# A change to a kernel

A Trainium2 kernel in raw Bass. Each change is traced through the code before it is run; then its result is given, and at the end why.

## The inputs

From the reference program:

~~~python
D_MODEL = 1024
BATCH = 1
SEQ = 512
DEPTH = 1
HG_WIDTH = D_MODEL // 2
HG_HEAD_DIM = 128
HG_HEADS = HG_WIDTH // HG_HEAD_DIM
ML_WIDTH = D_MODEL - HG_WIDTH
ML_V_DIM = 128
ML_HEADS = ML_WIDTH // ML_V_DIM
ML_QK_DIM = ML_V_DIM // 2
D_MIX = HG_WIDTH + ML_WIDTH
CONV_WIDTH = 4
D_FF = 2816
CHUNK = 64
EPS = 1e-6
SPLIT_SIZES = (HG_WIDTH, HG_WIDTH, HG_WIDTH, HG_WIDTH,
               ML_HEADS * ML_QK_DIM, ML_HEADS * ML_QK_DIM,
               ML_WIDTH, ML_WIDTH,
               ML_HEADS, ML_HEADS)
D_IN = 4 * HG_WIDTH + 2 * ML_HEADS * ML_QK_DIM + 2 * ML_WIDTH + 2 * ML_HEADS
PLE_DIM = 256
FFN_RES_WEIGHT = 0.5
NORM_EPS = 1e-6
Q_BLOCK = 128
MLA_HEADS = 8
MLA_NOPE = 64
MLA_ROPE = 32
MLA_QK = MLA_NOPE + MLA_ROPE
MLA_V = 64
Q_LORA = 384
KV_LORA = 256
ROPE_BASE = 10000.0
SB_HEADS = 8
SB_HEAD_DIM = 64
SB_WIDTH = SB_HEADS * SB_HEAD_DIM
MLA_WIDTH = MLA_HEADS * MLA_V
COL_CQ = Q_LORA
COL_CKV = KV_LORA
COL_KROPE = MLA_ROPE
COL_SB = 3 * SB_WIDTH
def setup_inputs(seed=0):
    out = dict(first_inputs(seed))
    for name, value in second_inputs(seed + 1).items():
        if name != "x":
            out[name + "_2"] = value
    return out
def setup_inputs(seed=0):
    import zlib
    import numpy as np
    out = dict(_drawn_inputs(seed))
    spreads = {}
    factors = {'conv_b': 4.801,
     'ffn1_norm_2': 8.0,
     'mix_norm_2': 8.0,
     'q_latent_norm_2': 8.0,
     'kv_latent_norm_2': 8.0,
     'q_head_norm_2': 8.0,
     'k_head_norm_2': 8.0,
     'ffn2_norm_2': 23.198,
     'ple_norm_2': 64.0,
     'p_2': 2.772,
     'w_ple_gate_2': 4.148,
     'w_ple_proj_2': 2.77}
    for name, (base, spread) in spreads.items():
        noise = np.random.default_rng([zlib.crc32(name.encode()), seed]).standard_normal(out[name].shape)
        drawn = base * np.exp(spread * noise) if base else spread * noise
        out[name] = __import__('jax').numpy.asarray(drawn.astype(out[name].dtype))
    for name, factor in factors.items():
        out[name] = (out[name] * factor).astype(out[name].dtype)
    return out
~~~

## The kernel

This version passes the check below. Parts that the changes do not touch are left out, as marked.

~~~python
import numpy as np
import concourse.bass as bass
from concourse import mybir
from concourse.alu_op_type import AluOpType as ALU
F32 = mybir.dt.float32
F32R = mybir.dt.float32r
I32 = mybir.dt.int32
U32 = mybir.dt.uint32
BF16 = mybir.dt.bfloat16
ACT = mybir.ActivationFunctionType
AX = mybir.AxisListType
P = 128
T = 512
NT = T // P
D = 1024
KD = D // P
DFF = 2816
KF = DFF // P
# ... lines 19 to 25 left out
AH = 8
NOPE, ROPE, QK, HV = 64, 32, 96, 64
KCQ, KCKV = 3, 2
HALF = KF // 2
# ... lines 30 to 33 left out
LEVELS = (1, 2, 4, 8, 16, 32)
# ... lines 35 to 47 left out
CAUSAL = [(i, i * P, P, i * P) for i in range(NT)] + [(0, P, 3 * P, T), (2, 3 * P, P, T + 3 * P), (1, 2 * P, 2 * P, 2 * T)]
N_CAUSAL = 2 * T + 2 * P
def causal_column(i, j):
    if i == j:
        return i * P
    return next(c + j * P - t0 for (n, t0, w, c) in CAUSAL[NT:] if n == i)
SUMMED = [(T, P, 0, 1), (T + P, 2 * T, P, 2), (T + P, 2 * P, T + P, 2), (T + 2 * P, 3 * P, 0, 2),
          (2 * T, 2 * P, T + P, 2), (2 * T + P, 3 * P, 0, 1)]
ROWS = [(3, 0), (2, T), (0, T + 3 * P), (1, 2 * T)]
GATE_AT = 18
LATENT_AT = KF - 2 * (KCQ + KCKV)
# ... lines 59 to 62 left out
CHUNKS = ([("ffn1_in", i) for i in range(2 * KF)] + [("ffn1_out", i) for i in range(KF)]
          + [("mix_in", i) for i in MIX_ORDER] + [("mix_out", i) for i in range(KD)]
          + [("ffn2_in", i) for i in range(2 * KF)] + [("ffn2_out", i) for i in range(KF)]
          + [("ffn3_in", i) for i in range(2 * KF)] + [("ffn3_out", i) for i in range(KF)]
          + [("proj_in", i) for i in range(34)] + [("q_up", i) for i in range(2)] + [("kv_up", i) for i in range(2)]
          + [("branch", i) for i in range(KD)] + [("proj_out", i) for i in range(KD)]
          + [("ffn4_in", i) for i in range(2 * KF)] + [("ffn4_out", i) for i in range(KF)]
          + [("embed", i) for i in range(10)])
NUMBER = {c: n for n, c in enumerate(CHUNKS)}
NORM = {name: n + 1 for n, name in enumerate(("hg", "ml", "ql", "kl", "heads"))}
SPREAD = {name: n + 1 for n, name in enumerate(
    [f"hg{h}" for h in range(HEADS)] + [f"ml{h}" for h in range(HEADS)] + [f"key{h}" for h in range(AH)])}
# ... lines 75 to 81 left out
LAST_OUT = [("ffn1_out", KF - 1), ("mix_out", KD - 1), ("ffn2_out", KF - 1), ("ffn3_out", KF - 1), ("proj_out", KD - 1),
            ("ffn4_out", KF - 1)]
OUT_FACTOR = (0.5, 1.0, 0.5, 0.5, 1.0, 0.5)
class Box:
    def __init__(self, nc, a, out):
# ... lines 87 to 100 left out
        self.split_sums = [place(f"split_sums{s}", N_CAUSAL, F32R, at + (s - PAIR) * 2 * SLOT * 4) for s in range(PAIR)]
# ... lines 102 to 108 left out
        self.diag = place("diag", NT * P, F32, at); at += NT * P * 4
        self.uhi = place("u_hi", KD * T, F32R, at)
        self.ulo = place("u_lo", KD * T, F32R, at + KD * T * 4)
        self.uf = place("u_f32", 2 * KD * T, F32, at)
        at += 2 * KD * T * 4
        self.hhi = place("hidden_hi", KF * T, F32R, at)
        self.hlo = place("hidden_lo", KF * T, F32R, at + KF * T * 4)
        self.big = place("work", 2 * KF * T, F32, at)
        self.psum = nc.alloc_psum_tensor("psum", [P, 8 * T], F32)
        self.ps = [self.psum[:, b * T:(b + 1) * T] for b in range(8)]
        self.y_ss, self.y_r, self.x_ss, self.x_r = (self.misc[:, NT * n:NT * (n + 1)] for n in range(4))
        self.eps = self.misc[:, 252:253], self.misc[:, 253:254]
        sem = nc.alloc_semaphore
        self.first_loaded, self.consts_loaded = sem("first_loaded"), sem("consts_loaded")
        self.x_loaded = [sem(f"x{t}_loaded") for t in range(NT)]
        self.bias_loaded, self.positions_loaded = sem("bias_loaded"), sem("positions_loaded")
        self.gains_loaded, self.p_loaded, self.stored = sem("gains_loaded"), sem("p_loaded"), sem("stored")
        self.w_landed = [sem(f"w_landed{s}") for s in range(RAW)]
        self.w_split, self.w_used = sem("w_split"), sem("w_used")
        self.post_loaded, self.y_ready, self.y_squared, self.y_root = sem("post_loaded"), sem("y_ready"), sem("y_squared"), sem("y_root")
        self.t_done, self.x_updated, self.x_squared, self.x_root = sem("t_done"), sem("x_updated"), sem("x_squared"), sem("x_root")
        self.eps_set, self.x_inv, self.y_inv = sem("eps_set"), sem("x_inv"), sem("y_inv")
        self.x_diag, self.x_turned, self.u_hi, self.u_lo = sem("x_diag"), sem("x_turned"), sem("u_hi_done"), sem("u_lo_done")
        self.norm_var, self.norm_root, self.norm_inv = sem("norm_var"), sem("norm_root"), sem("norm_inv")
        self.diag_done, self.spread_done = sem("diag_done"), sem("spread_done")
        self.silu_done, self.multiplied = sem("silu_done"), sem("multiplied")
        self.hid_hi, self.hid_lo = sem("hid_hi"), sem("hid_lo")
        self.proj_scaled = sem("proj_scaled")
        self.pair_hi, self.pair_lo = sem("pair_hi"), sem("pair_lo")
        self.qf_taken, self.filled, self.gates_taken = sem("qf_taken"), sem("filled"), sem("gates_taken")
        self.lb_step, self.lb_exp, self.k_done, self.logf_done = sem("lb_step"), sem("lb_exp"), sem("k_done"), sem("logf_done")
        self.s_zero, self.g_done, self.ends_done = sem("s_zero"), sem("g_done"), sem("ends_done")
        self.expo_in, self.expo, self.level_mul = sem("expo_in"), sem("expo"), sem("level_mul")
        self.scored, self.kept = sem("scored"), sem("kept")
        self.turned, self.turned_copied = sem("turned"), sem("turned_copied")
        self.kv_done, self.state_done = sem("kv_done"), sem("state_done")
        self.hd_out, self.hd_copied, self.hd_sq, self.hd_summed = sem("hd_out"), sem("hd_copied"), sem("hd_sq"), sem("hd_summed")
        self.hd_normed, self.hd_gated = sem("hd_normed"), sem("hd_gated")
        self.conv_step, self.conv_silu = sem("conv_step"), sem("conv_silu")
        self.seq_dve, self.seq_act, self.rows_turned, self.cols_done = sem("seq_dve"), sem("seq_act"), sem("rows_turned"), sem("cols_done")
        self.m_spread, self.decay_in, self.decayed = sem("m_spread"), sem("decay_in"), sem("decayed")
        self.qk_product, self.weighed, self.masked, self.den_done = sem("qk_product"), sem("weighed"), sem("masked"), sem("den_done")
        self.den_step = sem("den_step")
        self.rope_step, self.rope_tables = sem("rope_step"), sem("rope_tables")
        self.lat_sq, self.lat_summed, self.lat_scaled = sem("lat_sq"), sem("lat_summed"), sem("lat_scaled")
        self.lat_hi, self.lat_lo, self.gate_sig = sem("lat_hi"), sem("lat_lo"), sem("gate_sig")
        self.k_sq, self.kr_sq, self.krot_scaled = sem("k_sq"), sem("kr_sq"), sem("krot_scaled")
        self.rot_done, self.rot_sin, self.rot_added = sem("rot_done"), sem("rot_sin"), sem("rot_added")
        self.up_done, self.q_sq, self.q_scaled, self.q_summed = sem("up_done"), sem("q_sq"), sem("q_scaled"), sem("q_summed")
        self.v_raw, self.k_scaled, self.k_rope, self.k_summed = sem("v_raw"), sem("k_scaled"), sem("k_rope"), sem("k_summed")
        self.v_turned, self.v_copied = sem("v_turned"), sem("v_copied")
# ... lines 160 to 162 left out
        self.z_added, self.z_weights, self.z_values, self.z_out = sem("z_added"), sem("z_weights"), sem("z_values"), sem("z_out")
        self.logits_done, self.row_max, self.neg_max = sem("logits_done"), sem("row_max"), sem("neg_max")
        self.probs_done, self.rs_inv, self.divided = sem("probs_done"), sem("rs_inv"), sem("divided")
        self.p_turned, self.p_copied, self.o_values, self.o_out = sem("p_turned"), sem("p_copied"), sem("o_values"), sem("o_out")
# ... lines 167 to 175 left out
    def B(self, n):
        return self.big[:, n * 4 * T:(n + 1) * 4 * T]
# ... lines 178 to 180 left out
def tile(t, i):
    return t[:, i * T:(i + 1) * T]
# ... lines 183 to 188 left out
def out_tile(k, i):
    return k.psum[:, OUT_BANK[i] * T:(OUT_BANK[i] + 2) * T]
# ... lines 191 to 200 left out
def turned_pair(k, p, t):
    return k.psum[:, TURN_BANK[p] * T + 2 * t * P:TURN_BANK[p] * T + 2 * (t + 1) * P]
def pair_of(u, t, p):
    return u[:, t * T + 2 * p * P:t * T + 2 * (p + 1) * P]
def wait_filled(k, eng, tile_number):
    behind = FILL[:FILL.index(tile_number) + 1]
# ... lines 207 to 211 left out
def sync_program(k):
    sp = k.nc.sync
    for n, (name, i) in enumerate(CHUNKS):
        src = k.a[name][i]
        if n >= RAW:
            sp.wait_ge(k.w_split, 2 * (n - RAW + 1))
        sp.dma_start(k.raw[n % RAW][:, 0:src.shape[-1]], src).then_inc(k.w_landed[n % RAW], 16)
    for n in range(2 * NT):
        h, i = n // NT, n % NT
        c = i * D + h * T
        sp.wait_ge(k.x_final, n + 1)
        sp.dma_start(k.out[:, c:c + T], k.x[:, c:c + T]).then_inc(k.stored, 16)
    sp.wait_ge(k.stored, 16 * 2 * NT)
def pool_split(k, n):
    pool = k.nc.gpsimd
    name, i = CHUNKS[n]
    cols = k.a[name][i].shape[-1]
    raw, hi, lo = k.raw[n % RAW][:, 0:cols], k.hi[n % PAIR][:, 0:cols], k.lo[n % PAIR][:, 0:cols]
    pool.wait_ge(k.w_landed[n % RAW], 16 * (n // RAW + 1))
    if n >= PAIR:
        pool.wait_ge(k.w_used, n - PAIR + 1)
# ... lines 233 to 243 stand in the diff
    pe.matmul(out, hi[:, cols], xhi, start=first, stop=False)
    pe.matmul(out, lo[:, cols], xhi, start=False, stop=False)
    return pe.matmul(out, hi[:, cols], xlo, start=False, stop=last)
def pe_dense(k, name, i, bank):
    pe = k.nc.tensor
    n, hi, lo = k.pair(name, i)
    pe.wait_ge(k.w_split, 2 * n + 2)
    for t in range(KD):
        m = mm3(pe, k.ps[bank], hi, lo, slice(t * P, (t + 1) * P), tile(k.uhi, t), tile(k.ulo, t), t == 0, t == KD - 1)
    m.then_inc(k.w_used, 1)
def pe_dense_half(k, s, name, i, bank, p):
    pe = k.nc.tensor
    n, hi, lo = k.pair(name, i)
    pe.wait_ge(k.w_split, 2 * n + 2)
    if p == 0:
        pe.wait_ge(k.u_lo, 2 * KD * s + 3 + i % 2)
    for place, t in enumerate(FEATURES):
        pe.wait_ge(k.u_lo, 2 * KD * s + KD * p + place + 1)
        m = mm3(pe, k.ps[bank][:, 2 * p * P:2 * (p + 1) * P], hi, lo, slice(t * P, (t + 1) * P),
                pair_of(k.uhi, t, p), pair_of(k.ulo, t, p), place == 0, place == KD - 1)
    if p:
        m.then_inc(k.w_used, 1)
def pe_turn_tile(k, s, i):
# ... lines 267 to 270 left out
    for t in range(KD):
        c = TURN_BANK[i // 2] * T + (2 * t + i % 2) * P
        m = pe.matmul(k.psum[:, c:c + P], x_tile(k, i)[:, t * P:(t + 1) * P], k.diag[:, i * P:(i + 1) * P], start=True, stop=True)
# ... lines 274 to 283 left out
def pe_out_tile(k, i, kk, hi, lo, xhi, xlo, h, last):
    pe = k.nc.tensor
    bank, tokens, cols = k.ps[OUT_BANK[i] + h], slice(kk * T + i * P, kk * T + (i + 1) * P), slice(h * T, (h + 1) * T)
    pe.matmul(bank, xhi[:, tokens], hi[:, cols], start=kk == 0, stop=False)
    pe.matmul(bank, xhi[:, tokens], lo[:, cols], start=False, stop=False)
    return pe.matmul(bank, xlo[:, tokens], hi[:, cols], start=False, stop=last)
def pe_out(k, st, name, count, xhi, xlo, ready, free, order):
    pe = k.nc.tensor
    for kk in range(count - TAIL):
        n, hi, lo = k.pair(name, kk)
        pe.wait_ge(k.w_split, 2 * n + 2)
        ready(kk)
        for i in order if kk == 0 else range(NT):
            if kk == 0:
                free(i)
            for h in range(2):
                m = pe_out_tile(k, i, kk, hi, lo, xhi, xlo, h, False)
# ... lines 301 to 303 left out
    for step, (i, part) in enumerate(steps):
        for kk in part:
            n, hi, lo = k.pair(name, kk)
            if step in (0, 2):
                pe.wait_ge(k.w_split, 2 * n + 2)
                ready(kk)
            for h in range(2):
                m = pe_out_tile(k, i, kk, hi, lo, xhi, xlo, h, kk == count - 1)
# ... lines 312 to 315 left out
def pe_spread(k, name, out, diag, rows=P):
    pe = k.nc.tensor
    pe.wait_ge(k.diag_done, SPREAD[name])
    pe.matmul(out, k.cst(C_ONE, rows), diag[:, :], start=True, stop=True).then_inc(k.spread_done, 1)
def pe_ffn(k, f, s):
    pe = k.nc.tensor
    pe_enter(k, s, FFN_IN[f])
    for c in range(2, 2 * KF):
# ... lines 324 to 326 left out
    def ready(kk):
        pe.wait_ge(k.hid_lo, KF * f + kk + 1)
    def free(i):
        if i < 2:
            pe_wait_taken(k, f, 2 * KF - 3 + 2 * i)
    pe_out(k, s, FFN_OUT[f], KF, k.hhi, k.hlo, ready, free, (2, 3, 0, 1))
def pe_wait_taken(k, f, c):
    if c % 2:
        k.nc.tensor.wait_ge(k.multiplied, KF * f + c // 2 + 1)
    else:
        k.nc.tensor.wait_ge(k.silu_done, KF * f + c // 2 + 1)
def pe_turn(k, src, dst_bank, n):
    pe = k.nc.tensor
    for q in range(n):
        m = pe.transpose(k.psum[:, dst_bank * T + q * P:dst_bank * T + (q + 1) * P], src[:, q * P:(q + 1) * P], k.cst(C_ID))
    m.then_inc(k.turned, 1)
def pe_causal_values(pe, out, v, w):
    blocks = sorted(CAUSAL, key=lambda x: (x[0], x[1]))
    for n, (i, t0, width, c) in enumerate(blocks):
        m = pe.matmul(out[:, t0:t0 + width], v(i), w[:, c:c + width], start=n == 0, stop=n == len(blocks) - 1, skip_group_check=True)
    return m
def pe_gated_mixer(k):
# ... lines 349 to 366 left out
    for n in range(len(LEVELS) + 1):
# ... lines 368 to 376 left out
        for s in range(4 * NT):
            c = slice(s * P, (s + 1) * P)
            m = pe.matmul(k.psum[:, c], w[:, c], w[:, c] if n else k.cst(C_ONE), start=True, stop=True)
        m.then_inc(k.scored, 1)
    last = len(LEVELS)
    pe.wait_ge(k.level_mul, last + 2)
    pe.wait_ge(k.kept, last + 1)
    pe_turn(k, work[(last + 1) % 3], 0, 4 * NT)
# ... lines 385 to 400 left out
    qe = work[(last + 2) % 3]
    pe.wait_ge(k.level_mul, last + 3)
# ... lines 403 to 425 left out
    pe.wait_ge(k.norm_var, NORM["hg"])
    for n, row in ((0, w), (1, z)):
        for i in range(NT):
            c = 32 + (n * NT + i) * HEADS
            m = pe.transpose(k.ps[6][:, c:c + HEADS], row[:, i * P:(i + 1) * P], k.const[0:HEADS, C_ID:C_ID + HEADS])
# ... lines 431 to 433 left out
    def decays(h):
# ... lines 435 to 450 left out
        for (i, t0, n, c) in CAUSAL:
            m = pe.matmul(k.psum[:, b0 * T + c:b0 * T + c + n], kh[:, i * P:(i + 1) * P], qh[:, t0:t0 + n], start=True, stop=True)
# ... lines 453 to 455 left out
    for h in range(HEADS):
# ... lines 457 to 459 left out
        pe_causal_values(pe, k.ps[b0], lambda i: v[:, (h * NT + i) * P:(h * NT + i + 1) * P], E).then_inc(k.hd_out, 1)
# ... lines 461 to 479 left out
    def ready(kk):
        pe.wait_ge(k.pair_lo, kk + 1)
# ... lines 482 to 484 left out
    pe_out(k, 1, "mix_out", KD, k.uhi, k.ulo, ready, free, range(NT))
# ... lines 486 to 494 left out
def state(k, c, h):
    return k.big[:, ((c - 1) * HEADS + h) * P:((c - 1) * HEADS + h + 1) * P]
def gate_rows(k):
    return tuple(tile(k.uf, n)[0:HEADS, :] for n in (KD + 4, 5, KD + 5))
LAT_HI = lambda k, t: tile(k.hlo, LATENT_AT + t)
LAT_LO = lambda k, t: tile(k.hlo, LATENT_AT + KCQ + KCKV + t)
# ... lines 501 to 541 left out
def pe_make_heads(k):
# ... lines 543 to 568 left out
    pe_turn(k, k.big[:, 14 * T:18 * T], 0, 4 * NT)
    def finish_k(h):
        ks, vt = k.sc[2 + h % 2], tile(k.big, 4 + h % 2)
# ... lines 572 to 578 left out
            pe.wait_ge(k.v_copied, h - 1)
        for i in range(NT):
            m = pe.transpose(k.ps[7 - 2 * (h % 2)][:, i * HV:(i + 1) * HV], vt[NOPE:P, i * P:(i + 1) * P], k.const[NOPE:P, C_ID + NOPE:C_ID + P])
        m.then_inc(k.v_turned, 1)
    for h in range(AH):
        if h >= 2:
            pe.wait_ge(k.k_scaled, h - 1)
        else:
            pe.wait_ge(k.turned_copied, 4)
        pe_up(k, "kv_up", h, P, KCKV, KCQ)
        if h:
            finish_k(h - 1)
    finish_k(AH - 1)
def half(h):
    return slice(h % 2 * HV, (h % 2 + 1) * HV)
class Heads:
    def __init__(self, k):
        row = lambda t, n: t[:, n * N_CAUSAL:(n + 1) * N_CAUSAL]
        self.Q = [tile(k.uf, h) for h in range(AH)]
# ... lines 598 to 604 stand in the diff
        self.mx, self.nb, self.rs = (k.misc[:, c:c + AH * NT] for c in (96, 130, 162))
        r = k.misc[:, 32:32 + 2 * AH * NT]
        self.r, self.rq, self.rk = r, r[:, 0:AH * NT], r[:, AH * NT:2 * AH * NT]
        self.diag = [tile(k.big, KF + LATENT_AT + n) for n in (3, 4)]
        masks = k.sc[5][:, :].bitcast(BF16)
# ... lines 610 to 617 stand in the diff
    def stick_logits(h):
        if h:
            pe.wait_ge(k.probs_done, h)
        else:
            pe.wait_ge(k.masks_done, 6)
            pe.wait_ge(k.k_scaled, AH)
        for i, t0, n, c in CAUSAL:
            m = pe.matmul(k.psum[:, A0 + c:A0 + c + n], H.sk[h // 2][half(h), i * P:(i + 1) * P], H.sq[h // 2][half(h), t0:t0 + n], start=True, stop=True)
        m.then_inc(k.z_logits, 1)
    def stick_sums(h):
        first = {}
        def add(c, n, lhs, rhs):
            b = c // T
            m = pe.matmul(k.psum[:, B0 + c:B0 + c + n], lhs, rhs, start=b not in first, stop=True, skip_group_check=b in first)
            first[b] = True
            return m
        if h:
            pe.wait_ge(k.p_copied, h)
        else:
            pe.wait_ge(k.key_scaled, AH)
            pe.wait_ge(k.v_copied, AH)
        for part, ready in ((H.soft_hi, k.soft_hi), (H.soft_lo, k.soft_lo)):
            pe.wait_ge(ready, h + 1)
            for c in range(0, N_CAUSAL, T):
                n = min(T, N_CAUSAL - c)
                add(c, n, H.nsuf, part[:, c:c + n])
            for c, first_from, step, blocks in SUMMED:
                if step == 0:
                    rhs = part[:, first_from:first_from + P].unsqueeze(1).broadcast_to([P, blocks, P])
                elif step == P:
                    rhs = part[:, first_from:first_from + blocks * P]
                else:
                    rhs = part.rearrange("p (b t) -> p b t", t=step)[:, :, first_from:first_from + P]
                add(c, blocks * P, H.none, rhs)
        m = add(0, T, H.id16, H.nge16.unsqueeze(1).broadcast_to([P, NT, P]))
        m.then_inc(k.soft_summed, 1)
    def logits(h):
        pe.wait_ge(k.z_copied, h + 1)
        pe.wait_ge(k.key_scaled, h + 1)
        for i, c in ROWS:
# ... lines 658 to 664 stand in the diff
        for i, c in ROWS:
            for j in range(i + 1):
# ... lines 667 to 686 stand in the diff
        pe_spread(k, f"key{h}", k.ps[4 + h % 2], H.diag[h % 2])
    pe.wait_ge(k.v_copied, AH)
    for h in range(AH):
        stick_logits(h)
        if h:
            stick_sums(h - 1)
        else:
            spread_key(0)
            spread_key(1)
# ... lines 696 to 710 stand in the diff
        n, hi, lo = k.pair("branch", j)
        pe.wait_ge(k.w_split, 2 * n + 2)
        b = 2 * (j % 2)
        if j >= 2:
# ... lines 715 to 721 stand in the diff
                    pe.wait_ge(k.pair_hi, KD + PAIRS.index(kk) + 1)
                    pe.wait_ge(k.pair_lo, KD + PAIRS.index(kk) + 1)
                m = mm3(pe, k.ps[b + part], hi, lo, slice(kk * P, (kk + 1) * P), tile(k.uhi, kk), tile(k.ulo, kk), t == 0, t == 3)
        m.then_inc(k.w_used, 1)
    def ready(kk):
        pe.wait_ge(k.merge_lo, kk + 1)
    def free(i):
        if i == 0:
            pe.wait_ge(k.p_copied, AH)
        elif i == 1:
            pe.wait_ge(k.z_out, AH)
            pe.wait_ge(k.o_out, AH)
        else:
            pe.wait_ge(k.merge_dve, 3 * (4 + i) + 2)
    pe_out(k, 4, "proj_out", KD, k.hhi, k.hlo[:, LO_AT * T:], ready, free, (0, 1, 2, 3))
GATE_BANK, PROJ_BANK = (4, 5, 6, 7), (0, 1, 2, 3)
def pe_embed(k):
    pe = k.nc.tensor
    def gate(h, c, tiles):
        n, hi, lo = k.pair("embed", 5 * h + c)
        pe.wait_ge(k.w_split, 2 * n + 2)
        for i in tiles:
            if h and c == 0:
                pe.wait_ge(k.e_sig, i + 1)
            for q in range(2):
                t = 2 * c + q
                tokens, cols = slice(t * T + i * P, t * T + (i + 1) * P), slice(q * T, (q + 1) * T)
                if h == 0:
                    pe.wait_ge(k.u_lo, 2 * KD * 6 + KD * (i // 2) + FEATURES.index(t) + 1)
                bank = k.ps[GATE_BANK[i]]
                pe.matmul(bank, k.uhi[:, tokens], hi[:, cols], start=t == 0, stop=False)
                pe.matmul(bank, k.uhi[:, tokens], lo[:, cols], start=False, stop=False)
                m = pe.matmul(bank, k.ulo[:, tokens], hi[:, cols], start=False, stop=t == KD - 1)
# ... lines 755 to 804 left out
def act_root(k, name, t):
    act = k.nc.scalar
    act.wait_ge(k.norm_var, NORM[name])
# ... lines 808 to 820 left out
def act_hi(k, s, p, places=range(KD)):
    act = k.nc.scalar
    for n in places:
# ... lines 824 to 828 left out
        act.activation(pair_of(k.uhi, t, p), turned_pair(k, p, t), ACT.Copy, scale=pre_gain(k, s, t)).then_inc(k.u_hi, 1)
# ... lines 830 to 860 left out
def act_ffn(k, f, s):
# ... lines 862 to 868 left out
    for i in range(KF):
        sg, hm = k.sc[1 + i % 2][:, :], k.sc[3 + i % 2][:, :]
        act.wait_ge(k.w_used, NUMBER[FFN_IN[f], 2 * i] + 1)
        if i >= 2:
            act.wait_ge(k.multiplied, KF * f + i - 1)
        act.activation(sg, k.ps[CHUNK_BANK[2 * i % 4]], ACT.Silu).then_inc(k.silu_done, 1)
        act.wait_ge(k.multiplied, KF * f + i + 1)
        act.copy(tile(k.hhi, i), hm).then_inc(k.hid_hi, 1)
    if f == 3:
        act.wait_ge(k.hid_hi, KF * (f + 1))
        act.wait_ge(k.hid_lo, KF * (f + 1))
        act.dma_start(k.scf[:, 3 * T:5 * T], k.a["p"]).then_inc(k.p_loaded, 16)
    act_out(k, s)
def act_gated_mixer(k):
    act = k.nc.scalar
    H, m = HEADS, k.misc
# ... lines 885 to 888 left out
    last = len(LEVELS)
    for i in range(8):
        act.wait_ge(k.w_used, NUMBER["mix_in", i] + 1)
        act.activation(tile(k.big, i), k.ps[CHUNK_BANK[i % 4]], ACT.Silu if i < 4 else ACT.Sigmoid).then_inc(k.qf_taken, 1)
    def take(tiles, function):
        for i in tiles:
            act.wait_ge(k.w_used, NUMBER["mix_in", i] + 1)
            act.activation(tile(k.big, i), k.ps[4 + FILL.index(i) % 4], function).then_inc(k.gates_taken, 1)
# ... lines 897 to 901 left out
    def exponents(n):
        w = work[n % 3]
        if n == last + 1:
            act.activation(m[:, 64:64 + H * NC], G.rearrange("p (c t) -> p c t", t=CH)[:, :, CH - 1], ACT.Exp).then_inc(k.ends_done, 1)
        if n <= last + 1:
# ... lines 907 to 915 left out
    for n in range(last + 1):
# ... lines 917 to 921 left out
    act.wait_ge(k.turned, 1)
    act.copy(k.B(9), k.psum[:, 0:4 * T]).then_inc(k.turned_copied, 1)
    act.wait_ge(k.turned, 2)
    act.wait_ge(k.level_mul, last + 2)
    act.copy(k.B(8), k.psum[:, 0:4 * T]).then_inc(k.turned_copied, 1)
# ... lines 927 to 948 left out
    act.wait_ge(k.turned, 3)
    act.copy(k.B(9), k.psum[:, 0:4 * T]).then_inc(k.turned_copied, 1)
# ... lines 951 to 953 left out
    def decayed(h):
        E = pair[h % 2][:, 0:N_CAUSAL]
# ... lines 956 to 959 left out
    for h in range(H):
        squares(H + h, tile(k.B(7), h))
        act.wait_ge(k.hd_gated, h + 1)
        act.copy(tile(k.uhi, h), tile(k.B(0), h)).then_inc(k.pair_hi, 1)
# ... lines 964 to 968 left out
    for h in range(H):
        act.wait_ge(k.hd_gated, H + h + 1)
        act.copy(tile(k.uhi, H + h), tile(k.B(2), h)).then_inc(k.pair_hi, 1)
    act_out(k, 1)
def act_attention_mixer(k):
# ... lines 974 to 979 left out
    def latent_squares(first, count):
        for n in range(count):
# ... lines 982 to 986 left out
            act.activation(k.sc[1 + n % 2][:, :], tile(k.big, first + n), ACT.Square).then_inc(k.lat_sq, 1)
    def latent_hi(t):
        act.wait_ge(k.lat_scaled, t + 1)
        act.copy(LAT_HI(k, t), tile(k.big, t)).then_inc(k.lat_hi, 1)
    def gate(i):
        act.wait_ge(k.w_used, NUMBER["proj_in", i] + 1)
        act.activation(tile(k.big, i), k.ps[CHUNK_BANK[i % 4]], ACT.Sigmoid).then_inc(k.gate_sig, 1)
# ... lines 994 to 1014 left out
def act_make_heads(k):
    act = k.nc.scalar
    act.dma_start(k.misc[0:QK, 128:130], k.a["head_gains"]).then_inc(k.gains_loaded, 16)
    kr, krot = tile(k.big, KCQ + KCKV)[ROPE_ROWS, :], k.sc[4]
# ... lines 1019 to 1028 left out
    act.wait_ge(k.turned, 4)
    act.copy(k.big[:, 14 * T:18 * T], k.psum[:, 0:4 * T]).then_inc(k.turned_copied, 1)
    for h in range(AH):
        ks, vt = k.sc[2 + h % 2], tile(k.big, 4 + h % 2)
# ... lines 1033 to 1042 left out
    act_root(k, "heads", k.misc[:, 32:32 + 2 * AH * NT])
def act_attend(k):
    act, H = k.nc.scalar, Heads(k)
    def stick_logits(h):
        s, zh = H.soft[h % 2], H.z[h % 2]
        act.wait_ge(k.z_logits, h + 1)
        if h >= 2:
            act.wait_ge(k.z_values, h - 1)
        act.copy(zh, k.psum[:, 0:N_CAUSAL]).then_inc(k.z_copied, 1)
        act.wait_ge(k.z_copied, h + 1)
        if h >= 2:
            act.wait_ge(k.soft_lo, h - 1)
        elif h == 0:
            act.wait_ge(k.k_summed, AH)
        act.activation(s, zh, ACT.Abs).then_inc(k.z_act, 1)
        act.wait_ge(k.z_act, 3 * h + 1)
        act.activation(s, s, ACT.Exp, scale=-1.0).then_inc(k.z_act, 1)
    def exponents(h):
        act.wait_ge(k.neg_max, h + 1)
        if h:
            act.wait_ge(k.p_turned, h)
        for n, (i, c) in enumerate(ROWS):
            x = h * NT + i
            a = act.activation(H.probs[:, c:c + (i + 1) * P], k.psum[:, c:c + (i + 1) * P], ACT.Exp,
                               bias=H.nb[:, x:x + 1], scale=H.rq[:, x:x + 1], accum_out=H.rs[:, x:x + 1])
        a.then_inc(k.probs_done, 1)
    def weigh(h):
        zh = H.z[h % 2]
        act.wait_ge(k.z_added, h + 1)
# ... lines 1072 to 1079 stand in the diff
        s = H.soft[h % 2]
        stick_logits(h)
        if h:
            weigh(h - 1)
        act.wait_ge(k.z_act, 3 * h + 2)
        act.activation(s, s, ACT.Ln, bias=1.0).then_inc(k.z_act, 1)
        exponents(h)
        act.wait_ge(k.soft_dve, 2 * (h + 1))
# ... lines 1088 to 1096 stand in the diff
    at = k.scf[:, 3 * T:5 * T]
    for t in range(2):
        act.copy(tile(k.hhi, t), tile(at, t)).then_inc(k.p_hi, 1)
    for h in range(2):
        for i in range(NT):
            if i < NT - 1:
                act.wait_ge(k.e_gate, 3 * h + i + 1)
            else:
                act.wait_ge(k.w_used, NUMBER["embed", 5 * h + 3] + 1)
            if h:
                act.wait_ge(k.x_final, i + 1)
            act.activation(e_buffer(k, i), k.ps[GATE_BANK[i]], ACT.Sigmoid).then_inc(k.e_sig, 1)
def e_buffer(k, i):
    return k.sc[(1, 2, 5, 6)[i]][:, :]
def scalar_program(k):
    act_load(k)
    act_ffn(k, 0, 0)
    act_gated_mixer(k)
    act_ffn(k, 1, 2)
# ... lines 1116 to 1120 left out
def dve_norm(k, name, dst, src, n):
    dve = k.nc.vector
    dve.tensor_scalar(dst, src, 1.0 / n, EPS, ALU.mult, ALU.add).then_inc(k.norm_var, 1)
    dve.wait_ge(k.norm_root, NORM[name])
    dve.reciprocal(dst, dst).then_inc(k.norm_inv, 1)
def dve_diag(k, name, cols, diag):
    d3 = diag[:, :].rearrange("p (i t) -> p i t", i=NT)
    ident = k.cst(C_ID).unsqueeze(1).broadcast_to([P, NT, P])
    k.nc.vector.tensor_tensor(d3, ident, cols.unsqueeze(2).broadcast_to([P, NT, P]), ALU.mult).then_inc(k.diag_done, 1)
def dve_root_x(k, s, i):
# ... lines 1131 to 1135 left out
    dve.tensor_scalar(k.diag[:, i * P:(i + 1) * P], k.cst(C_ID), r, None, ALU.mult).then_inc(k.x_diag, 1)
def dve_lo(k, s, p, places=range(KD)):
    dve = k.nc.vector
    for n in places:
        t = FEATURES[n]
        dve.wait_ge(k.u_hi, 2 * KD * s + KD * p + n + 1)
        dve.scalar_tensor_tensor(out=pair_of(k.ulo, t, p), in0=turned_pair(k, p, t), scalar=pre_gain(k, s, t),
                                 in1=pair_of(k.uhi, t, p).bitcast(F32), op0=ALU.mult, op1=ALU.subtract).then_inc(k.u_lo, 1)
# ... lines 1144 to 1190 left out
def dve_ffn(k, f, s):
# ... lines 1192 to 1194 left out
    for i in range(KF):
        sg, hm = k.sc[1 + i % 2][:, :], k.sc[3 + i % 2][:, :]
        dve.wait_ge(k.w_used, NUMBER[FFN_IN[f], 2 * i + 1] + 1)
        dve.wait_ge(k.silu_done, KF * f + i + 1)
        if i >= 2:
            dve.wait_ge(k.hid_hi, KF * f + i - 1)
            dve.wait_ge(k.hid_lo, KF * f + i - 1)
        dve.tensor_tensor(hm, sg, k.ps[CHUNK_BANK[(2 * i + 1) % 4]], ALU.mult).then_inc(k.multiplied, 1)
        dve.wait_ge(k.hid_hi, KF * f + i + 1)
        dve.tensor_tensor(tile(k.hlo, i), hm, tile(k.hhi, i).bitcast(F32), ALU.subtract).then_inc(k.hid_lo, 1)
    dve_out(k, s)
def dve_gated_mixer(k):
    dve = k.nc.vector
    H, m = HEADS, k.misc
    dve.wait_ge(k.bias_loaded, 16)
    dve.wait_ge(k.consts_loaded, 16)
    q, kk, v_in, gate = k.B(0), k.B(1), k.B(2), k.B(3)
    logf, G, S = k.B(7), k.B(8), k.scf[:, T:5 * T]
    def evacuate(first, count):
        for idx in range(first, first + count):
# ... lines 1215 to 1217 left out
            to = k.sc[5][:, :] if i == 28 else tile(k.big, i)
# ... lines 1219 to 1224 left out
    dve.tensor_tensor(e[:, 0:H], l0, top, ALU.subtract).then_inc(k.lb_step, 1)
    dve.tensor_tensor(e[:, H:2 * H], l1, top, ALU.subtract).then_inc(k.lb_step, 1)
# ... lines 1227 to 1236 left out
    for h in range(H):
        t = slice(h * T, (h + 1) * T)
        d = dve.tensor_scalar(logf[:, t], kk[:, t], rest[:, h:h + 1], lb[:, h:h + 1], ALU.mult, ALU.add)
    d.then_inc(k.lb_step, 1)
    dve.wait_ge(k.lb_step, 8)
    dve.tensor_scalar(kk, logf, -1.0, 1.0, ALU.mult, ALU.add).then_inc(k.k_done, 1)
    work = (k.B(9), k.B(10), k.B(7))
    last = len(LEVELS)
    dve.memset(S, 0.0).then_inc(k.s_zero, 1)
    dve.wait_ge(k.k_done, 1)
    dve.tensor_tensor(work[0], q, kk, ALU.mult).then_inc(k.level_mul, 1)
# ... lines 1248 to 1258 left out
    def exponents(n):
# ... lines 1260 to 1262 left out
        if n <= last:
# ... lines 1264 to 1266 left out
            dve.tensor_tensor(w4[:, :, 0, :], g_end, g4[:, :, 0, :], ALU.subtract)
            dve.tensor_tensor(w4[:, :, 1, :], g4[:, :, 1, :], g_end, ALU.subtract).then_inc(k.expo_in, 1)
        elif n == last + 1:
            dve.tensor_tensor(w.rearrange("p (c t) -> p c t", t=CH), G3[:, :, CH - 1:CH].broadcast_to([P, H * NC, CH]),
                              G3, ALU.subtract).then_inc(k.expo_in, 1)
    def multiply(n):
        w = work[n % 3]
        dve.wait_ge(k.expo, n)
        if n <= last:
            size = LEVELS[n - 1]
            w4, q4, k4 = cut(w, size), cut(q, size), cut(kk, size)
            dve.tensor_tensor(w4[:, :, 0, :], w4[:, :, 0, :], k4[:, :, 0, :], ALU.mult)
            dve.tensor_tensor(w4[:, :, 1, :], w4[:, :, 1, :], q4[:, :, 1, :], ALU.mult).then_inc(k.level_mul, 1)
        else:
            dve.tensor_tensor(w, w, kk if n == last + 1 else q, ALU.mult).then_inc(k.level_mul, 1)
    def keep(n):
# ... lines 1283 to 1286 left out
        ps3 = k.psum[:, 0:4 * T].rearrange("p (s t) -> p s t", t=P)
# ... lines 1288 to 1302 left out
    for n in range(last + 1):
# ... lines 1304 to 1312 left out
    keep(last)
    multiply(last + 2)
    for c in range(NC - 1):
# ... lines 1316 to 1320 left out
        if c == 0:
            dve.wait_ge(k.level_mul, last + 3)
            dve.tensor_copy(k.big[:, 0:T], k.ps[b]).then_inc(k.state_done, 1)
# ... lines 1324 to 1332 left out
    for h in range(H):
# ... lines 1334 to 1342 left out
        elif h == 1:
            dve.wait_ge(k.seq_act, 3)
            dve.wait_ge(k.seq_dve, 3)
            dve.scalar_tensor_tensor(out=lf, in0=z, scalar=0.0, in1=lf, op0=ALU.min, op1=ALU.subtract).then_inc(k.seq_dve, 1)
            dve.wait_ge(k.seq_dve, 4)
            dve.tensor_tensor_scan(B, ones, lf, 0.0, ALU.mult, ALU.add).then_inc(k.seq_dve, 1)
        elif h == 2:
            dve.wait_ge(k.seq_dve, 5)
            dve.tensor_tensor(w, li, B, ALU.subtract).then_inc(k.seq_dve, 1)
# ... lines 1352 to 1363 left out
    def decays(h):
# ... lines 1365 to 1368 left out
        for (i, t0, n, c) in CAUSAL:
            d = dve.tensor_scalar(pair[h % 2][:, c:c + n], k.ps[7][:, t0:t0 + n], w_col(i, h), 0.0, ALU.subtract, ALU.max)
        d.then_inc(k.decay_in, 1)
    def weigh(h):
# ... lines 1373 to 1375 left out
        dve.scalar_tensor_tensor(out=E[:, 0:N_CAUSAL], in0=k.psum[:, b0 * T:b0 * T + N_CAUSAL], scalar=ML_QK ** -0.5,
                                 in1=E[:, 0:N_CAUSAL], op0=ALU.mult, op1=ALU.mult).then_inc(k.weighed, 1)
# ... lines 1378 to 1390 left out
    def left(n, dst):
        dve.wait_ge(k.pair_hi, n + 1)
        dve.tensor_tensor(tile(k.ulo, n), tile(dst, n % H), tile(k.uhi, n).bitcast(F32), ALU.subtract).then_inc(k.pair_lo, 1)
# ... lines 1394 to 1396 left out
    dve.wait_ge(k.norm_inv, NORM["hg"])
# ... lines 1398 to 1429 left out
    dve.wait_ge(k.norm_inv, NORM["ml"])
# ... lines 1431 to 1472 left out
def dve_attention_mixer(k):
    dve = k.nc.vector
    dve_rope_tables(k)
    def latent_norm(name, first, count, bank):
# ... lines 1477 to 1479 left out
        dve.wait_ge(k.norm_inv, NORM[name])
    def latent(t, name, n):
        x = tile(k.big, t)
        dve.scalar_tensor_tensor(out=x, in0=x, scalar=k.par(name, n), in1=k.sc[3][:, :], op0=ALU.mult, op1=ALU.mult).then_inc(k.lat_scaled, 1)
        dve.wait_ge(k.lat_hi, t + 1)
        dve.tensor_tensor(LAT_LO(k, t), x, LAT_HI(k, t).bitcast(F32), ALU.subtract).then_inc(k.lat_lo, 1)
    for i in range(GATE_AT + 3):
        if i < GATE_AT:
            dve.wait_ge(k.w_used, NUMBER["proj_in", i] + 1)
            dve.tensor_copy(tile(k.big, i), k.ps[CHUNK_BANK[i % 4]]).then_inc(k.proj_scaled, 1)
# ... lines 1490 to 1511 left out
def dve_make_heads(k):
    dve, H = k.nc.vector, Heads(k)
    q_gain, k_gain = k.misc[0:QK, 128:129], k.misc[0:QK, 129:130]
    kr, krot = tile(k.big, KCQ + KCKV)[ROPE_ROWS, :], k.sc[4]
# ... lines 1516 to 1520 left out
    def rotate_q(h):
        if h == 1:
            dve.wait_ge(k.kr_sq, 2)
        dve_rotate(k, h + 1, H.Q[h][ROPE_ROWS, :], 2 + h % 2, tile(k.big, 4 + h % 2))
# ... lines 1525 to 1530 left out
    stick_q = k.big[:, 6 * T:10 * T]
    dve.tensor_scalar(stick_q, stick_q, HV ** -0.5, None, ALU.mult).then_inc(k.masks_done, 1)
    dve.wait_ge(k.rot_added, 1 + AH)
    for to, c in ((H.id16, C_ID), (H.ngt16, C_NGT), (H.nge16, C_NGE), (H.nsuf, C_NSUF), (H.none, C_NONE)):
        dve.tensor_copy(to, k.cst(c)).then_inc(k.masks_done, 1)
    def turned_values(h):
        dve.wait_ge(k.v_turned, h + 1)
        dve.tensor_copy(H.v[:, h * NT * HV:(h + 1) * NT * HV], k.ps[7 - 2 * (h % 2)][:, 0:NT * HV]).then_inc(k.v_copied, 1)
# ... lines 1539 to 1542 left out
            turned_values(h - 1)
    turned_values(AH - 1)
    dve.wait_ge(k.k_summed, AH)
    dve_norm(k, "heads", H.r, k.ps[6][:, 0:2 * AH * NT], QK)
    dve.wait_ge(k.norm_inv, NORM["heads"])
    dve.tensor_scalar(H.rq, H.rq, QK ** -0.5, None, ALU.mult).then_inc(k.rq_scaled, 1)
def dve_attend(k):
    dve, H = k.nc.vector, Heads(k)
    B0 = 3 * T
    def key_diag(h):
        if h >= 2:
            dve.wait_ge(k.spread_done, SPREAD[f"key{h - 2}"])
        dve_diag(k, f"key{h}", H.rk[:, h * NT:(h + 1) * NT], H.diag[h % 2])
    def scale_key(h):
        dve.wait_ge(k.spread_done, SPREAD[f"key{h}"])
        dve.wait_ge(k.k_rope, h + 1)
        dve.tensor_tensor(H.K[h][0:QK, :], H.K[h][0:QK, :], k.ps[4 + h % 2][0:QK, :], ALU.mult).then_inc(k.key_scaled, 1)
    def add_sums(h):
        zh = H.z[h % 2]
# ... lines 1562 to 1569 stand in the diff
        dve.wait_ge(k.row_max, h + 1)
        hs = slice(h * NT, (h + 1) * NT)
# ... lines 1572 to 1580 stand in the diff
    def mla_out(h):
        dve.wait_ge(k.o_values, h + 1)
        dve.tensor_copy(H.o[h // 2][half(h), :], k.ps[6][half(h), :]).then_inc(k.o_out, 1)
    def softplus(h):
        s, zh = H.soft[h % 2], H.z[h % 2]
        dve.wait_ge(k.z_act, 3 * h + 3)
        dve.scalar_tensor_tensor(out=s, in0=zh, scalar=0.0, in1=s, op0=ALU.max, op1=ALU.add).then_inc(k.soft_dve, 1)
        dve.wait_ge(k.soft_dve, 2 * h + 1)
        dve_mask(k, s, C_LT).then_inc(k.soft_dve, 1)
    def split(h):
        dve.wait_ge(k.soft_hi, h + 1)
        dve.tensor_tensor(H.soft_lo, H.soft[h % 2], H.soft_hi.bitcast(F32), ALU.subtract).then_inc(k.soft_lo, 1)
    def divide(h):
# ... lines 1594 to 1606 stand in the diff
    for h in range(AH):
        if h:
            add_sums(h - 1)
        else:
            key_diag(0)
            key_diag(1)
            scale_key(0)
        maxima(h)
# ... lines 1615 to 1636 stand in the diff
    for j in range(KD):
        x, y, b = k.sc[j % 2][:, :], k.sc[2 + j % 2][:, :], 2 * (j % 2)
        dve.wait_ge(k.w_used, NUMBER["branch", j] + 1)
        dve.tensor_tensor(x, k.ps[b], tile(k.big, GATE_AT + j), ALU.mult).then_inc(k.merge_dve, 1)
        dve.tensor_tensor(y, k.ps[b + 1], tile(k.big, GATE_AT + KD + j), ALU.mult).then_inc(k.merge_dve, 1)
        dve.wait_ge(k.merge_dve, 3 * j + 2)
        dve.tensor_tensor(x, x, y, ALU.add).then_inc(k.merge_dve, 1)
        dve.wait_ge(k.merge_dve, 3 * j + 3)
        dve.wait_ge(k.merge_hi, j + 1)
        dve.tensor_tensor(tile(k.hlo, LO_AT + j), x, tile(k.hhi, j).bitcast(F32), ALU.subtract).then_inc(k.merge_lo, 1)
def dve_embed(k):
    dve = k.nc.vector
    dve.wait_ge(k.p_loaded, 16)
    at = k.scf[:, 3 * T:5 * T]
    for t in range(2):
        dve.wait_ge(k.p_hi, t + 1)
        dve.tensor_tensor(tile(k.hlo, t), tile(at, t), tile(k.hhi, t).bitcast(F32), ALU.subtract).then_inc(k.p_lo, 1)
    for h in range(2):
        for i in range(NT):
# ... lines 1656 to 1686 left out
def ffn_in(w):
    t = lhs_tiles(w)
    return np.ascontiguousarray(t.reshape(2, KF, P, -1).transpose(1, 0, 2, 3)).reshape(2 * KF, P, -1)
# ... lines 1690 to 1709 left out
def constants():
# ... lines 1711 to 1720 left out
    for n, h in enumerate(LEVELS):
# ... lines 1722 to 1731 left out
def layout(i):
# ... lines 1733 to 1741 left out
    return {
# ... lines 1743 to 1752 left out
        "q_up": head_tiles(f["w_q_up_2"][0], QK), "kv_up": head_tiles(f["w_kv_up_2"][0], NOPE + HV),
# ... lines 1754 to 1772 left out
~~~

## The check

Each version is built for the chip and then run in the instruction-level simulator with its race detector on. The run must end, and the outputs must be finite and agree with the reference within bounds. A version can fail by a data race, a semaphore race, a deadlock, NaN or inf, wrong values, a read of memory that it has not written, or a refusal by the build. The simulator fills memory that was never written with NaN and refuses most reads of bytes that still belong to an earlier tile. The race detector takes semaphore waits and drains, with what follows from them, as order. Queue order serves between TensorE's matmuls and transposes, except in the row-tile case below; on another engine it does not order a compute instruction's write after an earlier compute instruction's read, whatever the distance. It also counts as data races, when nothing orders them, two engines on one PSUM bank and 32-partition quadrant, reads included; two matmuls from different row tiles of one tiling mode into one bank and quadrant; and two Pool instructions in which different Q7 cores both read or both write the same 16 partitions, the cores being counted from each operand's start partition. A wait on an engine's compute instruction covers its earlier compute instructions. Most reads of SBUF or PSUM bytes last written under another tensor's name are refused, padding included.

## Change 1, to the kernel above

~~~diff
--- before.py
+++ after.py
@@ -233,11 +233,25 @@
     pool.tensor_scalar(hi, raw, 1.0, 1.0, ALU.mult, ALU.mult).then_inc(k.w_split, 1)
     pool.wait_ge(k.w_split, 2 * n + 1)
     pool.tensor_tensor(lo, raw, hi.bitcast(F32), ALU.subtract).then_inc(k.w_split, 1)
+def pool_attend(k):
+    pool, H = k.nc.gpsimd, Heads(k)
+    def pairs(h):
+        for n in COMPLETE.get(h, ()):
+            pool.wait_ge(k.pair_hi, KD + PAIRS.index(n) + 1)
+            pool.tensor_tensor(tile(k.ulo, n), H.o[n], tile(k.uhi, n).bitcast(F32), ALU.subtract).then_inc(k.pair_lo, 1)
+    for h in range(AH):
+        pool.wait_ge(k.rs_inv, h + 1)
+        for i, c in ROWS:
+            w = H.probs[:, c:c + (i + 1) * P]
+            d = pool.tensor_scalar(w, w, H.rs[:, h * NT + i:h * NT + i + 1], None, ALU.mult)
+        d.then_inc(k.divided, 1)
+        pairs(h)
 def gpsimd_program(k):
     pool = k.nc.gpsimd
     spare = NUMBER["branch", 0] + 1
     for n in range(len(CHUNKS)):
         if n == spare:
+            pool_attend(k)
             pool.wait_ge(k.soft_summed, AH)
         pool_split(k, n)
 def mm3(pe, out, hi, lo, cols, xhi, xlo, first, last):
@@ -598,7 +612,8 @@
         self.K = [tile(k.uf, KD + h) for h in range(AH)]
         self.v, self.sv = k.B(0), k.big[:, 14 * T:18 * T]
         self.sq, self.sk = [tile(k.big, 6 + n) for n in range(4)], [tile(k.big, 10 + n) for n in range(4)]
-        self.probs, self.turned, *self.z = (row(k.big[:, (KF + LATENT_AT) * T:], n) for n in range(4))
+        self.probs, turned, *self.z = (row(k.big[:, (KF + LATENT_AT) * T:], n) for n in range(4))
+        self.turned = [[(0, N_CAUSAL, turned)], [(0, 2 * T, k.big[:, 4 * T:6 * T]), (2 * T, N_CAUSAL, k.diag[:, 0:N_CAUSAL - 2 * T])]]
         self.soft = [row(k.scf, n) for n in range(2)]
         free = NUMBER["branch", 0] % PAIR
         self.soft_hi, self.soft_lo = k.split_sums[(free + 1) % PAIR][:, :], k.split_sums[(free + 2) % PAIR][:, :]
@@ -610,8 +625,11 @@
         self.id16, self.ngt16, self.nge16 = (masks[:, n * P:(n + 1) * P] for n in range(3))
         self.nsuf, self.none = k.sums_lhs[:, 0:P], k.sums_lhs[:, P:2 * P]
         self.o = self.sk + self.sq
-COMPLETE = {1: [0], 3: [1], 4: [4], 5: [2, 5], 6: [6], 7: [3, 7]}
+    def turned_at(self, h, c, n):
+        return next(x[:, c - a:c - a + n] for a, b, x in self.turned[h % 2] if a <= c and c + n <= b)
+COMPLETE = {3: [0], 4: [4], 5: [1, 5], 6: [6], 7: [2], 8: [7, 3]}
 PAIRS = [n for h in sorted(COMPLETE) for n in COMPLETE[h]]
+CAUSAL_BLOCKS = sorted(CAUSAL, key=lambda x: (x[0], x[1]))
 def pe_attend(k):
     pe, H = k.nc.tensor, Heads(k)
     A0, B0 = 0, 3 * T
@@ -658,7 +676,8 @@
             n = (i + 1) * P
             pe.matmul(k.psum[:, c:c + n], H.Q[h][0:QK, i * P:(i + 1) * P], H.K[h][0:QK, 0:n], start=True, stop=True)
             m = pe.matmul(k.psum[:, c + n - P:c + n], H.id16, H.ngt16, start=False, stop=True, skip_group_check=True)
-        m.then_inc(k.logits_done, 1)
+            if i in (ROWS[0][0], ROWS[-1][0]):
+                m.then_inc(k.logits_done, 1)
     def transpose(h):
         pe.wait_ge(k.divided, h + 1)
         pe.wait_ge(k.z_added, h + 1)
@@ -667,20 +686,29 @@
                 to = B0 + causal_column(j, i)
                 m = pe.transpose(k.psum[:, to:to + P], H.probs[:, c + j * P:c + (j + 1) * P], k.cst(C_ID))
         m.then_inc(k.p_turned, 1)
-    def stick_values(h):
-        pe.wait_ge(k.z_weights, h + 1)
-        if h:
-            pe.wait_ge(k.z_out, h)
-        v_at = lambda i: H.sv[:, ((h // 2) * NT + i) * P + h % 2 * HV:((h // 2) * NT + i) * P + (h % 2 + 1) * HV]
-        pe_causal_values(pe, k.ps[7][half(h), :], v_at, H.z[h % 2]).then_inc(k.z_values, 1)
-    def mla_values(h):
-        pe.wait_ge(k.p_copied, h + 1)
-        if h:
-            pe.wait_ge(k.o_out, h)
-        else:
-            pe.wait_ge(k.norm_var, NORM["heads"])
-        v_at = lambda i: H.v[:, (h * NT + i) * HV:(h * NT + i + 1) * HV]
-        pe_causal_values(pe, k.ps[6][half(h), :], v_at, H.turned).then_inc(k.o_values, 1)
+    def values(h, m):
+        if h is not None:
+            pe.wait_ge(k.z_weights, h + 1)
+            if h:
+                pe.wait_ge(k.z_out, h)
+        if m is not None:
+            pe.wait_ge(k.p_copied, m + 1)
+            if m:
+                pe.wait_ge(k.o_out, m)
+            else:
+                pe.wait_ge(k.norm_var, NORM["heads"])
+        last = len(CAUSAL_BLOCKS) - 1
+        for n, (i, t0, width, c) in enumerate(CAUSAL_BLOCKS):
+            if h is not None:
+                v = H.sv[:, ((h // 2) * NT + i) * P + h % 2 * HV:((h // 2) * NT + i) * P + (h % 2 + 1) * HV]
+                z = pe.matmul(k.ps[7][half(h), t0:t0 + width], v, H.z[h % 2][:, c:c + width], start=n == 0, stop=n == last, skip_group_check=True)
+            if m is not None:
+                v = H.v[:, (m * NT + i) * HV:(m * NT + i + 1) * HV]
+                o = pe.matmul(k.ps[6][half(m), t0:t0 + width], v, H.turned_at(m, c, width), start=n == 0, stop=n == last, skip_group_check=True)
+        if h is not None:
+            z.then_inc(k.z_values, 1)
+        if m is not None:
+            o.then_inc(k.o_values, 1)
     def spread_key(h):
         if h >= 2:
             pe.wait_ge(k.key_scaled, h - 1)
@@ -696,15 +724,14 @@
         logits(h)
         if h:
             transpose(h - 1)
-            stick_values(h - 1)
-            mla_values(h - 1)
+            values(h - 1, h - 2 if h > 1 else None)
         else:
             for n in range(2, AH):
                 spread_key(n)
     stick_sums(AH - 1)
     transpose(AH - 1)
-    stick_values(AH - 1)
-    mla_values(AH - 1)
+    values(AH - 1, AH - 2)
+    values(None, AH - 1)
 def pe_merge(k):
     pe = k.nc.tensor
     for j in range(KD):
@@ -715,7 +742,7 @@
             pe.wait_ge(k.merge_dve, 3 * (j - 2) + 2)
         else:
             pe.wait_ge(k.probs_done, AH)
-        for part in range(2):
+        for part in (1, 0):
             for t in range(4):
                 kk = 4 * part + t
                 if j == 0:
@@ -1072,8 +1099,10 @@
         act.activation(zh, zh, ACT.Exp).then_inc(k.z_weights, 1)
     def pairs(h):
         for n in COMPLETE.get(h, ()):
-            act.wait_ge(k.o_out, h + 1)
-            act.wait_ge(k.z_out, h + 1)
+            if n < 4:
+                act.wait_ge(k.o_out, 2 * n + 2)
+            else:
+                act.wait_ge(k.z_out, 2 * n - 6)
             act.copy(tile(k.uhi, n), H.o[n]).then_inc(k.pair_hi, 1)
     act.preload_act_table_set("natural_log_exp_and_others")
     for h in range(AH):
@@ -1088,9 +1117,9 @@
         if h:
             act.wait_ge(k.soft_summed, h)
         act.copy(H.soft_hi, s).then_inc(k.soft_hi, 1)
-        pairs(h - 1)
+        pairs(h)
     weigh(AH - 1)
-    pairs(AH - 1)
+    pairs(AH)
 def act_embed(k):
     act = k.nc.scalar
     act.wait_ge(k.p_loaded, 16)
@@ -1562,8 +1591,10 @@
         dve.wait_ge(k.soft_summed, h + 1)
         dve.tensor_tensor(zh, zh, k.psum[:, B0:B0 + N_CAUSAL], ALU.add).then_inc(k.z_added, 1)
     def maxima(h):
-        dve.wait_ge(k.logits_done, h + 1)
-        for i, c in ROWS:
+        dve.wait_ge(k.logits_done, 2 * h + 1)
+        for n, (i, c) in enumerate(ROWS):
+            if n == 1:
+                dve.wait_ge(k.logits_done, 2 * h + 2)
             x = h * NT + i
             d = dve.tensor_reduce(H.mx[:, x:x + 1], k.psum[:, c:c + (i + 1) * P], AX.X, ALU.max)
         d.then_inc(k.row_max, 1)
@@ -1572,9 +1603,11 @@
         dve.scalar_tensor_tensor(out=H.nb[:, hs], in0=H.mx[:, hs], scalar=-1.0, in1=H.rq[:, hs], op0=ALU.mult, op1=ALU.mult).then_inc(k.neg_max, 1)
     def turned(h):
         dve.wait_ge(k.p_turned, h + 1)
-        if h:
-            dve.wait_ge(k.o_values, h)
-        dve.tensor_copy(H.turned, k.psum[:, B0:B0 + N_CAUSAL]).then_inc(k.p_copied, 1)
+        if h >= 2:
+            dve.wait_ge(k.o_values, h - 1)
+        for a, b, x in H.turned[h % 2]:
+            d = dve.tensor_copy(x[:, 0:b - a], k.psum[:, B0 + a:B0 + b])
+        d.then_inc(k.p_copied, 1)
     def stick_out(h):
         dve.wait_ge(k.z_values, h + 1)
         dve.tensor_copy(H.o[4 + h // 2][half(h), :], k.ps[7][half(h), :]).then_inc(k.z_out, 1)
@@ -1594,13 +1627,8 @@
         hs = slice(h * NT, (h + 1) * NT)
         dve.wait_ge(k.probs_done, h + 1)
         dve.reciprocal(H.rs[:, hs], H.rs[:, hs]).then_inc(k.rs_inv, 1)
-        dve.wait_ge(k.rs_inv, h + 1)
-        for i, c in ROWS:
-            w = H.probs[:, c:c + (i + 1) * P]
-            d = dve.tensor_scalar(w, w, H.rs[:, h * NT + i:h * NT + i + 1], None, ALU.mult)
-        d.then_inc(k.divided, 1)
-    def pairs(h):
-        for n in COMPLETE.get(h, ()):
+    def last_pairs():
+        for n in COMPLETE[AH]:
             dve.wait_ge(k.pair_hi, KD + PAIRS.index(n) + 1)
             dve.tensor_tensor(tile(k.ulo, n), H.o[n], tile(k.uhi, n).bitcast(F32), ALU.subtract).then_inc(k.pair_lo, 1)
     dve.wait_ge(k.rq_scaled, 1)
@@ -1615,22 +1643,22 @@
         if h:
             turned(h - 1)
             stick_out(h - 1)
+            if h > 1:
+                mla_out(h - 2)
         softplus(h)
-        if h:
-            mla_out(h - 1)
-        else:
+        if h == 0:
             for n in range(1, AH):
                 if n + 1 < AH:
                     key_diag(n + 1)
                 scale_key(n)
         split(h)
         divide(h)
-        pairs(h - 1)
     add_sums(AH - 1)
     turned(AH - 1)
     stick_out(AH - 1)
+    mla_out(AH - 2)
     mla_out(AH - 1)
-    pairs(AH - 1)
+    last_pairs()
 def dve_merge(k):
     dve = k.nc.vector
     dve.wait_ge(k.gate_sig, 16)
~~~

### Trace

1. The hunks, in order.
   - `pool_attend` is added on Pool. It scales `H.probs` by `H.rs` (`divided`) and writes `ulo` tiles for `COMPLETE` keys 0 to 7 (`pair_lo`). It is called at `n == spare`.
   - `H.turned` becomes two buffers: even heads keep the old row, odd heads use `k.big[:, 4T:6T]` plus `k.diag[:, 0:256]`.
   - `turned_at`, a new `COMPLETE`, the derived `PAIRS`, and `CAUSAL_BLOCKS` appear.
   - `logits_done` now counts two per head.
   - `values(h, m)` interleaves bank 7 and bank 6 matmuls, with MLA values one head later.
   - `pe_merge` takes part 1 first.
   - ACT `pairs` waits on `o_out` or `z_out` by tile, and is called with `h`.
   - DVE `maxima` has two waits, and `turned` waits `o_values` h-1 and makes one or two copies.
   - The DVE division is gone. `last_pairs` writes only the tiles of key 8. `mla_out` moves one head later.

2. Division on Pool. DVE runs `dve.reciprocal(...).then_inc(k.rs_inv, 1)` after `probs_done`, and Pool waits `rs_inv, h + 1`. That orders both the ACT writes of `probs` and the DVE write of `rs` before Pool. PE waits `divided, h + 1` before it transposes, and ACT rewrites `probs` for head h only after `p_turned, h`. Operands are SBUF, 128 partitions, starting at partition 0, so each Q7 core stays on its own 16. The `[P, 1]` scalar touches no PSUM. The removed DVE wait on `rs_inv` is replaced by Pool's.

3. Pool placement. Could Pool's stall starve anybody? Branch chunk 0 is split before `n == spare`. The old code already stopped Pool there until `soft_summed, AH`. No attend instruction waits for a later `w_split`, so nothing starves.

4. `logits_done`. For head 0, PE increments after row 3 (bank 0) and after row 1 (bank 2). DVE waits 1 and reads bank 0 while PE writes banks 1 and 2, then waits 2. For head 7 the values are 15 and 16. ACT `exponents` waits `neg_max`, which follows all maxima. No bank is shared, and the counts match.

5. New turned buffers. The blocks by column are 0..511 in four parts, 512..895, 896..1023 and 1024..1279. The odd segments are 0..1023 and 1024..1279, so `turned_at` always finds one. `k.diag` has 512 columns and 256 are used. `big[:, 4T:6T]` held `vt` during `make_heads`. PE read it before `v_turned`, and DVE reaches `turned(1)` after `v_copied`, `k_summed` and several exchanges with ACT. Before reading, PE waits `p_copied, m + 1`, which sits on the last copy and covers the first. The names are `work` and `diag`, written and read as such. For `k.diag`, the next residual use comes after `mla_out(7)`, which waits for `o_values` 8. Reuse: `turned(2)` waits `o_values` 1 (head 0 done), and `turned(7)` waits 6 (head 5 done). Both close.

6. `values`. At h=1 it runs `values(0, None)`. At h=2 it runs `values(1, 0)`: bank 7 partitions 64..127 and bank 6 partitions 0..63. At the end come `values(7, 6)` and `values(None, 7)`. Each start is the first matmul of its bank and half. By the Trainium skill's PSUM page, `first_mm` clears bits only in its own bank and the quadrants written, so the interleaving does not disturb the sums. All contractions use 128 rows, so there is one row tile. DVE reads bank 7 after `z_values`, when only bank 6 can still be written. Bank 6 is rewritten only after `o_out, m`.

7. Deadlock check for the later `mla_out`. DVE at h=2 runs `turned(1)`, `stick_out(1)`, `mla_out(0)`, the last needing `values(1, 0)`. PE there needs `z_weights` 2 (ACT `weigh(1)`, fed by `add_sums(1)`), `z_out` 1 and `p_copied` 1, all earlier. At the end `values(None, 7)` needs `o_out` 7 from `mla_out(6)`, which needs only `values(7, 6)`. No cycle.

8. ACT `pairs`. `PAIRS` becomes [0, 4, 1, 5, 6, 2, 7, 3]. Tile 0 at h=3 waits `o_out` 2 (`mla_out(1)`, DVE h=3). Tile 1 at h=5 waits `o_out` 4. Tile 2 at h=7 waits `o_out` 6 (`mla_out(5)`, DVE h=7). Tile 4 waits `z_out` 2, tile 7 waits `z_out` 8, tile 3 waits `o_out` 8. `uhi` tile n overlays `Q[n]`, and `ulo` tile n overlays `K[n]`. Among the tightest cases is tile 4 at h=4: ACT has passed `exponents(4)`, hence `neg_max` 5, hence both logits counts of head 4. Pool's write to `ulo` tile 4 follows through `pair_hi`. Clean.

9. `pair_lo` now has two producers. Is their order fixed? Past the base count KD, Pool adds the increments for tiles 0, 4, 1, 5, 6 and 2. DVE adds those for tiles 7 and 3. Pool's sixth increment is in `pairs(7)`, after `divided` 8: it waits `pair_hi, KD + 6`, then runs `tensor_tensor(tile(k.ulo, 2), ...).then_inc(k.pair_lo, 1)`. DVE's first waits `pair_hi, KD + 7`.

10. The chain to DVE's pair is `divided` 8, `transpose(7)`, `p_turned` 8, `turned(7)`, `values(None, 7)`, `mla_out(7)`, and ACT's copies of tiles 7 and 3. It leaves Pool at `divided` 8, before the tile 2 subtraction. ACT's copies wait only `z_out` 8 and `o_out` 8. DVE never waits on `pair_lo`. Pool's fifth increment (tile 6, `pairs(6)`) precedes `divided` 8 and is ordered. The sixth is ordered against neither DVE increment.

11. The consumer. In `pe_merge` at j=0, PE waits `pair_lo` at KD+2 (tile 4), KD+4 (5), KD+5 (6) and KD+7 (7). Up to KD+5 only Pool's increments can be the ones meant. KD+7 can be reached by Pool's six plus DVE's one, or by Pool's five plus DVE's two. Part 0 then waits KD+1, KD+3 and KD+6 (tile 2). With Pool's sixth outstanding and both DVE increments in, the count is KD+7, so the KD+6 wait passes and PE reads `tile(k.ulo, 2)` before Pool has written it. The KD+8 wait for tile 3 comes after that read.

12. Could another wait cover Pool's tile 2? PE waits `w_split, 2 * n + 2` for branch 0, whose split Pool issued before `pool_attend`. Branch 1's split would cover it, but PE waits for that only at j=1. `pair_hi` is ACT's. No cover exists at j=0.

13. Part order in `pe_merge`. Banks 0 and 1 at j=0 follow `probs_done, AH`. Bank 3 at j=1 follows the DVE pairs, hence `turned(7)`. The final matmul still carries `w_used`. No fault here.

14. Weighing. Data movement, buffers, banks and progress all close. In a typical timing Pool's subtraction ends well before DVE's pair, so values would probably be right. The order is not established by any semaphore, though, and the KD+7 wait can be met by different increments from Pool and DVE. The unordered read of `ulo` tile 2 follows from that same fault and comes later. The forecast is a semaphore race on `pair_lo`, with a data race report as the less likely label.

Verdict before the run: it fails with a semaphore race (chance of passing: 8 in 100).

### Result

The version failed with a semaphore race.

~~~text
SemaphoreRace: DVE (I-17208) increments semaphore 142:pair_lo from 15 to 16 and is not ordered after PE (I-11703)'s wait for it >= 15, which can be met by Pool (I-2245) (incremented it to 14) and also by this update: on hardware the wait may pass after either.
~~~

## Why change 1 failed

Another version passed the same check. Against the failing version:

~~~diff
--- before.py
+++ after.py
@@ -134,7 +134,7 @@
         self.silu_done, self.multiplied = sem("silu_done"), sem("multiplied")
         self.hid_hi, self.hid_lo = sem("hid_hi"), sem("hid_lo")
         self.proj_scaled = sem("proj_scaled")
-        self.pair_hi, self.pair_lo = sem("pair_hi"), sem("pair_lo")
+        self.pair_hi, self.pair_lo, self.last_lo = sem("pair_hi"), sem("pair_lo"), sem("last_lo")
         self.qf_taken, self.filled, self.gates_taken = sem("qf_taken"), sem("filled"), sem("gates_taken")
         self.lb_step, self.lb_exp, self.k_done, self.logf_done = sem("lb_step"), sem("lb_exp"), sem("k_done"), sem("logf_done")
         self.s_zero, self.g_done, self.ends_done = sem("s_zero"), sem("g_done"), sem("ends_done")
@@ -747,7 +747,10 @@
                 kk = 4 * part + t
                 if j == 0:
                     pe.wait_ge(k.pair_hi, KD + PAIRS.index(kk) + 1)
-                    pe.wait_ge(k.pair_lo, KD + PAIRS.index(kk) + 1)
+                    if kk in COMPLETE[AH]:
+                        pe.wait_ge(k.last_lo, COMPLETE[AH].index(kk) + 1)
+                    else:
+                        pe.wait_ge(k.pair_lo, KD + PAIRS.index(kk) + 1)
                 m = mm3(pe, k.ps[b + part], hi, lo, slice(kk * P, (kk + 1) * P), tile(k.uhi, kk), tile(k.ulo, kk), t == 0, t == 3)
         m.then_inc(k.w_used, 1)
     def ready(kk):
@@ -1630,7 +1633,7 @@
     def last_pairs():
         for n in COMPLETE[AH]:
             dve.wait_ge(k.pair_hi, KD + PAIRS.index(n) + 1)
-            dve.tensor_tensor(tile(k.ulo, n), H.o[n], tile(k.uhi, n).bitcast(F32), ALU.subtract).then_inc(k.pair_lo, 1)
+            dve.tensor_tensor(tile(k.ulo, n), H.o[n], tile(k.uhi, n).bitcast(F32), ALU.subtract).then_inc(k.last_lo, 1)
     dve.wait_ge(k.rq_scaled, 1)
     for h in range(AH):
         if h:
~~~

From `COMPLETE`, `PAIRS` is [0, 4, 1, 5, 6, 2, 7, 3]. With KD = 8, Pool raises `pair_lo` to 9..14 for tiles 0, 4, 1, 5, 6, 2, while DVE's `last_pairs` adds two increments for tiles 7 and 3. In `pe_merge` at j = 0, tile 7 waits for KD + 7 = 15.

DVE's last pairs depend on Pool only through `divided` 8, which Pool issues before `pairs(7)`. Nothing orders Pool's sixth increment, tile 2, against either DVE one. Fifteen can be 8 + 6 + 1, or 8 + 5 + 2 with tile 2 missing. The message fits this: DVE's step from 15 to 16 could meet PE's `>= 15` in place of Pool's step to 14.

The deciding rule, that an increment which can meet a wait in place of one it counted must be ordered after the wait, is the message's. The replaced kernel incremented for all attend pairs on DVE, in one queue.

The repair creates `last_lo`, moves DVE's increments to it, and has PE wait for 1 and 2 there. Past the base count KD, `pair_lo` then has only Pool's attend increments, waited for up to 14. That is a cure.

By the code a chip could be harmed: at 8 + 5 + 2 the tile 2 wait for 14 also passes, and PE reads `tile(k.ulo, 2)` before Pool writes it. Such a lag was not run.

The trace in hindsight. Steps 9 to 12 decided it: two producers, the fork after `divided` 8, the two ways to reach KD + 7, and no covering `w_split` wait at j = 0. The recount agrees with the message: KD + 7 = 15, Pool's sixth gives 14, DVE's second gives 16. Step 5 leans on left-out lines for the other users of `big[:, 4 * T:6 * T]` and `k.diag`. The passing version keeps the new turned buffers, the interleaved `values`, the split `logits_done` and the Pool division, so the simulator has no objection to them; on a chip they were not run. The premature read of `ulo` tile 2, named as a consequence, is gone there, since 14 now needs Pool's sixth increment.

To carry over. When a change divides one semaphore's increments between two engines, list each wait's possible sums with the slower engine's last increment missing, and check that each increment a wait does not count is ordered after that wait or after the increments it counts; a shared earlier hand-off such as `divided` covers only what was issued before it.
